# A change to a kernel

A Trainium2 kernel in raw Bass. Each change is traced through the code before it is run; then its result is given, and at the end why.

## The inputs

From the reference program:

~~~python
D_MODEL = 1024
BATCH = 1
SEQ = 512
DEPTH = 2
HEAD_DIM = 64
BLOCK = 128
DIFF_HEADS = 6
DIFF_QK_DIM = HEAD_DIM // 2
DIFF_V_DIM = HEAD_DIM
DIFF_WIDTH = DIFF_HEADS * DIFF_V_DIM
GMLP_GROUPS = 4
GMLP_GROUP_DIM = 64
GMLP_WIDTH = GMLP_GROUPS * GMLP_GROUP_DIM
CHUNK = 128
SWA_HEADS = 6
SWA_KV_HEADS = 2
SWA_GROUP = SWA_HEADS // SWA_KV_HEADS
SWA_WIDTH = SWA_HEADS * HEAD_DIM
WINDOW = 128
MIX_WIDTH = DIFF_WIDTH + GMLP_WIDTH + SWA_WIDTH
IN_SIZES = (DIFF_HEADS * 2 * DIFF_QK_DIM, DIFF_HEADS * 2 * DIFF_QK_DIM, DIFF_WIDTH,
            GMLP_WIDTH, GMLP_WIDTH,
            SWA_WIDTH, SWA_KV_HEADS * HEAD_DIM, SWA_KV_HEADS * HEAD_DIM)
IN_WIDTH = 384 + 384 + 384 + 256 + 256 + 384 + 128 + 128
D_FF = ((-(-8 * D_MODEL // 3) + 255) // 256) * 256
PLE_DIM = 256
N_ATTN_HEADS = DIFF_HEADS + SWA_HEADS
ALIBI_MAX_EXP = 8.0
EPS = 1e-6
NEG_INF = -1e30
RET_HEADS = 4
RET_DK = 128
RET_DV = 128
RET_CHUNK = 128
RET_THETA = 10000.0
DIL_HEADS = 8
DIL_DH = 64
def setup_inputs(seed=0):
    out = dict(first_inputs(seed))
    for name, value in second_inputs(seed + 1).items():
        if name != "x":
            out[name + "_2"] = value
    return out
def setup_inputs(seed=0):
    import zlib
    import numpy as np
    out = dict(_drawn_inputs(seed))
    spreads = {}
    factors = {'lam_q2': 6.723,
     'gmlp_ln_b': 4.587,
     'swa_sinks': 5.18,
     'g_ple_gate': 3.877,
     'ffn_pre_norm_2': 4.539,
     'gla_b_a_2': 5.654,
     'ffn_post_norm_2': 4.741}
    for name, (base, spread) in spreads.items():
        noise = np.random.default_rng([zlib.crc32(name.encode()), seed]).standard_normal(out[name].shape)
        drawn = base * np.exp(spread * noise) if base else spread * noise
        out[name] = __import__('jax').numpy.asarray(drawn.astype(out[name].dtype))
    for name, factor in factors.items():
        out[name] = (out[name] * factor).astype(out[name].dtype)
    return out
~~~

## The kernel

This version passes the check below. Parts that the changes do not touch are left out, as marked.

~~~python
import math
from contextlib import ExitStack
import numpy as np
import concourse.bass as bass
from concourse import mybir
F32 = mybir.dt.float32
F32R = mybir.dt.float32r
I32 = mybir.dt.int32
ACT = mybir.ActivationFunctionType
ALU = mybir.AluOpType
AX = mybir.AxisListType
P = 128
D = 1024
S = 512
# ... lines 15 to 18 left out
FT = 2816 // P
LAYERS = 2
RING = 4
UNIT = 8 * P
PLAIN, PAIRS_ST = 12, 16
BLOCK = UNIT // 2
A11, A12, S1, S3, S2, S4, A22 = range(7)
B11, T1, T2, B21, B22, T3, T4 = range(7)
# ... lines 27 to 34 left out
BACK = (2, 0, 3, 4, 5, 1, 6, 7)
# ... lines 36 to 63 left out
        self.n, self.u0, self.w0, self.e0, self.m0, self.moving = n, u0, w0, e0, m0, moving
def plan():
    u, w, e, m, out = 0, 0, len(LIN), 0, {}
    for name, n, banks, moving in linears():
# ... lines 68 to 74 left out
    at, n = {}, 0
# ... lines 76 to 82 left out
        at[name] = n
# ... lines 84 to 89 left out
def program(nc, x_in, p_in, weights, cols_in, gmlp_in, dist_in, ident_in, rotary_in,
            ret_dil_in, gla_in, wa2_in, y_out):
    lin, UNITS = plan()
    col_at, NCOL = column_layout()
    with ExitStack() as ctx:
# ... lines 95 to 98 left out
        at = {}
# ... lines 100 to 104 left out
        mvh = sb("mvh", [P, KT, S], F32R)
        mvl = sb("mvl", [P, KT, S], F32R)
        big, big_r = sb_shared("big", [P, 28, S], F32R, F32)
        y, y_r = sb_shared("y", [P, KT, S], F32R, F32)
        w_raw = sb("w_raw", [P, RING, UNIT])
        w_hi = sb("w_hi", [P, RING, UNIT], F32R)
        w_lo, w_sum = sb_shared("w_lo", [P, RING, UNIT], F32, F32R)
# ... lines 112 to 151 left out
        banks = [ctx.enter_context(nc.psum_tensor(f"bank{i}", [P, 512], F32)) for i in range(8)]
# ... lines 153 to 157 left out
        w_hi_ready, w_lo_ready, lo_by_dve = sem("w_hi_ready"), sem("w_lo_ready"), sem("lo_by_dve")
        unit_done, half_done = sem("unit_done"), sem("half_done")
        mv_free, mixed_free, mix_in_free = sem("mv_free"), sem("mixed_free"), sem("mix_in_free")
        out_done, last_out = sem("out_done"), sem("last_out")
        bank_free = sem("bank_free")
        mv_hi, mv_lo = sem("mv_hi"), sem("mv_lo")
# ... lines 164 to 171 left out
        silu_done, hidden_ready = sem("silu_done"), sem("hidden_ready")
# ... lines 173 to 206 left out
        st_sum, st_hi, st_lo = sem("st_sum"), sem("st_hi"), sem("st_lo")
        st_prod, st_copy, st_u = sem("st_prod"), sem("st_copy"), sem("st_u")
# ... lines 209 to 212 left out
        def unit_loop(eng, n, body, tail=0):
# ... lines 214 to 413 left out
        FFN = {n: FT * i for i, n in enumerate(("a_ffn_in0", "a_ffn_in1", "b_pre_in0", "b_post_in0", "b_pre_in1",
                                                "b_post_in1"))}
        def ffn_no(name):
            return FFN[name.replace("out", "in")] // FT
        class Pairs:
            def __init__(self, name):
                L, i = lin[name], ffn_no(name)
                self.u0, self.e0, self.i = L.u0, L.e0, i
                self.f0 = FFN[name] + PLAIN // 2
                self.g0 = L.e0 + PLAIN
                self.sum0, self.hi0, self.lo0 = 64 * i, 116 * i, 116 * i
                self.prod0, self.copy0, self.u_0 = 115 * i, 48 * i, PAIRS_ST * i
                self.form0 = 7 * i
                self.loads0 = 32 * (PAIRS_ST // 2) * i
                m = 4 if name[0] == "a" else 0
                wide = lambda t: t.rearrange("p a (b c) -> p (a b) c", c=S // 2)
                late = [wide(t[:, m + j:m + j + 2, :]) for t in (mvh, mvl) for j in (0, 2)]
                def homes(y, big, scr):
                    ys = [wide(y[:, 2 * j:2 * j + 2, :]) for j in range(1, 4)]
                    tail = [wide(big[:, FT + 2 * j:FT + 2 * j + 2, :]) for j in range(3)]
                    return {B11: ys[0], T3: ys[1], T1: ys[2], B21: tail[0], B22: tail[1], T2: tail[2],
                            T4: wide(scr[:, 6:8, :])}
                self.full, self.low = homes(y, big, scr), homes(y_r, big_r, scr_r)
                tabs = [tab_r[:, 1024 * j:1024 * (j + 1)].rearrange("p (a c) -> p a c", c=S // 2) for j in range(2)]
                pair = lambda t: t.rearrange("p (s a) (b c) -> p s (a b) c", s=2, c=S // 2)
                self.normal = [pair(y[:, 2:6, :]), pair(big[:, FT:FT + 4, :])]
                self.high = {B11: wide(scr_r[:, 8:10, :]), T1: tabs[0], T2: tabs[1]}
                self.high.update(zip((B21, B22, T3, T4), late))
            def block(self, of, form, n=1):
                at = (2 * (self.u0 % RING) + form) % 8
                return of[:, at // 2:(at + n + 1) // 2, :].rearrange("p a b -> p (a b)")[
                    :, at % 2 * BLOCK:at % 2 * BLOCK + n * BLOCK]
            def hi(self, form, n=1):
                return self.block(w_hi, form, n)
            def lo(self, form, n=1):
                return self.block(w_lo, form, n)
            def sum(self, form, n=1):
                return self.block(w_sum, form, n)
            def raw(self, p, row, half):
                return w_raw[:, (self.u0 + 2 * (p % 2) + row) % RING, half * BLOCK:(half + 1) * BLOCK]
            def chain_bank(self, p):
                return banks[4 if p % 2 else 6]
            def side_bank(self, p):
                return banks[5 if p % 2 else 7]
# ... lines 458 to 461 left out
        parted = scr[:, 2:4, :]
        fifth = scr[:, 4, :].rearrange("p (a c) -> p a c", c=S // 2)
        DOWN_BEFORE = {"b_mix_in0": "b_pre_out0", "b_mix_in1": "b_pre_out1", "b_pre_in1": "b_post_out0"}
        def hidden_slot(name):
            return 0 if name[0] == "a" else 4
# ... lines 467 to 481 left out
        def _(sp):
            def load(u, slot):
                return sp.dma_start(w_raw[:, slot, :], weights[bass.ds(u, 1), :, :].rearrange("u p n -> p (u n)"))
            sp.dma_start(cols[:, :], cols_in).then_inc(cols_loaded, 16)
            for u in range(RING):
                load(u, u).then_inc(w_loaded[u], 16)
                for k in ((0,), (1,), (2, 3), (4, 5, 6, 7))[u]:
                    sp.dma_start(x[:, k, :], x_in[:, k, :]).then_inc(x_loaded[k], 16)
            sp.dma_start(ident[:, :], ident_in).then_inc(consts, 16)
            def plain(c0, c1, w0, after=None):
                for c in range(c0, min(c0 + RING, c1)) if after else ():
                    sp.wait_ge(st_lo, after.lo0 + 7 * (PAIRS_ST - 1 + (c - c0) // 2) + 2)
# ... lines 494 to 496 left out
                if turns:
                    with sp.Fori(0, turns) as t:
                        for j in range(RING):
                            sp.wait_ge(w_lo_ready, t * RING + c0 - RING + j + 1)
                            load(t * RING + w0 + c0 + j, (c0 + j) % RING).then_inc(w_loaded[(c0 + j) % RING], 16)
                for c in range(c0 + turns * RING, c1):
                    sp.wait_ge(w_lo_ready, c - RING + 1)
                    load(w0 + c, c % RING).then_inc(w_loaded[c % RING], 16)
            def pairs(name):
                L, st = lin[name], Pairs(name)
                def load_pair(t, p):
                    for row in range(2):
                        slot = (L.u0 + 2 * (p % 2) + row) % RING
                        load(t * 4 + L.w0 + PLAIN + 2 * p + row, slot).then_inc(st_loaded[p % 2], 16)
                for p in range(2):
                    sp.wait_ge(w_lo_ready, L.u0 + PLAIN - RING + 2 * p + 2)
                    load_pair(0, p)
                def body(t, p):
                    sp.wait_ge(st_lo, t * 14 + st.lo0 + 7 * (p - 1) + 2)
                    load_pair(t, p)
                with sp.Fori(0, PAIRS_ST // 2 - 1) as t:
                    for j in range(2):
                        body(t, 2 + j)
            c0, after = RING, None
            for name in [n for n in lin if in_pairs(n)]:
                L = lin[name]
                before = Pairs(after) if after else None
                plain(c0, L.u0 + PLAIN, L.w0 - L.u0, before)
                pairs(name)
                c0, after = L.u0 + PLAIN, name
            plain(c0, UNITS, lin[after].w0 - lin[after].u0 + 2 * FT - PLAIN, Pairs(after))
            for half in range(2):
                for k in range(0, KT, 2):
                    sp.wait_ge(y_ready, KT * half + k + 2)
                    sp.dma_start(y_out[:, k:k + 2, HALF[half]], y[:, k:k + 2, HALF[half]]).then_inc(out_stored, 16)
            sp.wait_ge(out_stored, 16 * KT)
        @block.gpsimd
        def _(pool):
            def split(u, slot, pieces=1):
                pool.wait_ge(w_hi_ready, u + 1)
# ... lines 537 to 540 left out
                last.then_inc(w_lo_ready, 1)
            def split_by_dve(n):
                pool.wait_ge(lo_by_dve, n)
                nc.gpsimd.memset(small[:, 312 + n % 8:313 + n % 8], 0.0).then_inc(w_lo_ready, 1)
# ... lines 545 to 727 left out
        def _(act):
# ... lines 729 to 829 left out
            def mixed_to_x(l):
                name, out = f"b_post_in{l}", lin[f"b_mix_out{l}"]
                def moved(k):
                    act.wait_ge(x_ready, XIN[name] + k + 1)
                    nc.scalar.activation(mvh[:, k, :], x[:, k, :], ACT.Copy, scale=col(f"b_post{l}", k)).then_inc(mv_hi, 1)
# ... lines 835 to 847 left out
            def ffn_in(name):
                L, st = lin[name], Pairs(name)
                def silu(s):
                    act.wait_ge(bank_free, L.e0 + s + 1)
                    ring = (s // 2) % 2
                    nc.scalar.activation(s1[:, ring, :], g1[:, ring, :], ACT.Silu).then_inc(silu_done, 1)
                def form_high(form):
                    order = (B11, T1, T2, T3, B22, B21, T4)
                    act.wait_ge(form_sum, st.form0 + order.index(form) + 1)
                    nc.scalar.activation(st.high[form], st.full[form], ACT.Copy).then_inc(form_hi, 1)
                def high(form, src, more=1):
                    nc.scalar.activation(st.hi(form), src, ACT.Copy).then_inc(st_hi, more)
                def raw_high(t, p, form, row, half, more=1):
                    act.wait_ge(st_loaded[p % 2], t * 32 + st.loads0 + 32 * (p // 2 + 1))
                    high(form, st.raw(p, row, half), more)
                def sum_high(t, q, form, more=1):
                    act.wait_ge(st_sum, t * 8 + st.sum0 + 4 * q + (S1, S2, S4, S3).index(form) + 1)
# ... lines 865 to 905 stand in the diff
                        silu(s)
                    if s == 4:
                        form_high(B11)
                    if s == 5:
                        form_high(T1)
                        form_high(T2)
                act.wait_ge(unit_done, L.u0 + 9)
# ... lines 913 to 926 stand in the diff
                period(0, PAIRS_ST - 2)
                period(0, PAIRS_ST - 1)
            def down_high(in_name, i):
                c, st = lin[in_name].u0 + PLAIN + i, Pairs(in_name)
                act.wait_ge(st_prod, st.prod0 + 7 * (PAIRS_ST - 1) + (5, 7, 7, 10)[i])
                weight_hi(c % RING, 16 * (c // RING + 1))
            def ffn_out(name, in_name, tail=0):
                L, f0, slot0 = lin[name], FFN[in_name], hidden_slot(name)
                def cast(t, s):
# ... lines 936 to 949 stand in the diff
                if name == "b_pre_out1":
                    act.dma_start(tab[:, 0:256], gla_in).then_inc(tables, 16)
                    act.dma_start(tab[0:33, 256:768], wa2_in).then_inc(tables, 16)
                if name[0] == "a":
                    l = int(name[-1])
                    act.wait_ge(p_loaded, 16 * (l + 1))
                    nc.scalar.activation(mvh[:, 4:6, :], y[:, 0:2, :], ACT.Copy).then_inc(p_hi, 1)
                def body(t, s):
                    after_unit(L, t, s)
                    cast(t, s + 4)
                unit_loop(act, FT - 4, body)
                for f in range(FT - 4, FT - max(tail, 1)):
                    after_unit(L, 0, f)
            def window_high(l, b):
                act.wait_ge(a_pv, 7 * l + 3 + b + 1)
                if b == 0:
                    act.wait_ge(unit_done, lin[f"a_in{l}"].u0 + 18)
                nc.scalar.activation(window_cat(mvh, b), banks[OUT][:, 0:3 * P].rearrange("p (a b) -> p a b", b=P),
                                     ACT.Copy).then_inc(mv_hi, 1)
            def mixer_slot(n):
# ... lines 970 to 977 left out
                def copy_pt(p):
# ... lines 979 to 982 left out
                    nc.scalar.activation(ptile[:, p % 2, 0:w], banks[(0, 6)[p % 2]][:, 0:w],
                                         ACT.Copy).then_inc(dil_pt_copied, 1)
# ... lines 985 to 988 left out
                if n in DIL_OUT_SLOT:
                    m = DIL_OUT_SLOT[n]
                    act.wait_ge(dil_turned, m + 1)
                    nc.scalar.activation(mvh[:, 4 + m, :], banks[MISC_B][:, :], ACT.Copy).then_inc(mv_hi, 1)
# ... lines 993 to 1250 left out
        def _(dve):
# ... lines 1252 to 1308 left out
            def low_weights(u):
                slot = u % RING
# ... lines 1311 to 1321 left out
            def enter_halves(name, gain, norm, update, beside):
                L = lin[name]
                low_weights(L.u0 + 1)
                def low(k, half):
                    at = part(half)
                    dve.wait_ge(mv_hi, L.m0 + KT * half + k + 1)
                    nc.vector.scalar_tensor_tensor(out=mvl[:, k, at], in0=x[:, k, at], scalar=col(gain, k),
                                                   in1=mvh[:, k, at].bitcast(F32), op0=ALU.mult,
                                                   op1=ALU.subtract).then_inc(mv_lo, 1)
# ... lines 1331 to 1357 left out
            def enter_mixed(l):
                L, gain, mixed = lin[f"b_post_in{l}"], f"b_post{l}", add_mix(l)
                def low(k):
                    dve.wait_ge(mv_hi, L.m0 + k + 1)
                    nc.vector.scalar_tensor_tensor(out=mvl[:, k, :], in0=x[:, k, :], scalar=col(gain, k),
                                                   in1=mvh[:, k, :].bitcast(F32), op0=ALU.mult,
                                                   op1=ALU.subtract).then_inc(mv_lo, 1)
# ... lines 1365 to 1371 left out
            def ffn_in(name):
                L, f0, st = lin[name], FFN[name], Pairs(name)
                def unit(s):
# ... lines 1375 to 1378 left out
                    if s % 2:
                        dve.wait_ge(silu_done, f0 + s // 2 + 1)
                        dve.wait_ge(bank_free, L.e0 + s + 1)
                        nc.vector.tensor_tensor(big[:, s // 2, :], s1[:, ring, :], u1[:, ring, :],
                                                ALU.mult).then_inc(hidden_ready, 1)
# ... lines 1384 to 1394 left out
                def form_low(form):
                    order = (B11, T1, T2, B21, B22, T3, T4)
                    dve.wait_ge(form_hi, st.form0 + order.index(form) + 1)
                    nc.vector.tensor_tensor(st.low[form], st.full[form], st.high[form].bitcast(F32),
                                            ALU.subtract).then_inc(form_lo, 1)
                def low(form, src, more, n=1):
                    nc.vector.tensor_tensor(st.lo(form, n), src, st.hi(form, n).bitcast(F32),
                                            ALU.subtract).then_inc(st_lo, more)
                def high_ready(t, q, n):
                    dve.wait_ge(st_hi, t * 14 + st.hi0 + 7 * q + n)
                def summed(t, q, form, a, b):
                    nc.vector.tensor_tensor(st.sum(form), a, b, ALU.add).then_inc(st_sum, 1)
                def sum_ready(t, q, n):
                    dve.wait_ge(st_sum, t * 8 + st.sum0 + 4 * q + n)
                def product_done(t, p, n):
                    dve.wait_ge(st_prod, t * 14 + st.prod0 + 7 * p + n)
                def first_sum(t, q):
                    summed(t, q, S1, st.raw(q, 1, 0), st.raw(q, 1, 1))
                def second_sum(t, q):
                    sum_ready(t, q, 1)
                    summed(t, q, S2, st.sum(S1), st.raw(q, 0, 0))
                def fourth_sum(t, q):
                    sum_ready(t, q, 2)
                    summed(t, q, S4, st.sum(S2), st.raw(q, 0, 1))
                def third_sum(t, q):
                    summed(t, q, S3, st.raw(q, 0, 0), st.raw(q, 1, 0))
                def hidden(t, p):
                    product_done(t, p + 1, 3)
                    dve.wait_ge(silu_done, t * 2 + st.f0 + p + 1)
                    dve.wait_ge(st_u, t * 2 + st.u_0 + p + 1)
                    dst = big[:, bass.ds(t * 2 + PLAIN // 2 + p, 1), :].rearrange("p a b -> p (a b)")
# ... lines 1426 to 1431 stand in the diff
                    if more:
                        high_ready(t, q, 2)
# ... lines 1434 to 1452 stand in the diff
                                            ALU.add).then_inc(bank_free, 1)
                    if more:
                        fourth_sum(t, q)
                    product_done(t, p, 7)
                    chained = st.chain_bank(p)
                    nc.vector.tensor_tensor(chained[:, S // 2:S], chained[:, 0:S // 2], fifth[:, p % 2, :],
                                            ALU.add).then_inc(st_u, 1)
                    if more:
                        third_sum(t, q)
                        high_ready(t, q, 7)
                        low(S2, st.sum(S2, 2), 2, 2)
                def tail():
# ... lines 1465 to 1472 left out
                    nc.vector.tensor_tensor(full[T1], full[B11], full[T3], ALU.subtract).then_inc(form_sum, 1)
                    unit(5)
                    dve.wait_ge(form_sum, st.form0 + 2)
                    nc.vector.scalar_tensor_tensor(out=full[T2], in0=full[T1], scalar=-1.0, in1=full[B22], op0=ALU.mult,
                                                   op1=ALU.subtract).then_inc(form_sum, 1)
                    nc.vector.tensor_tensor(full[T3], full[B22], full[T3], ALU.subtract).then_inc(form_sum, 3)
                    dve.wait_ge(form_sum, st.form0 + 3)
                    nc.vector.scalar_tensor_tensor(out=full[T4], in0=full[T2], scalar=-1.0, in1=full[B21], op0=ALU.mult,
                                                   op1=ALU.subtract).then_inc(form_sum, 1)
# ... lines 1482 to 1484 left out
                    form_low(T1)
                    form_low(T2)
                    unit(8)
                    high_ready(0, 0, 2)
# ... lines 1489 to 1505 stand in the diff
                        form_low(form)
                    period(0, 0)
                    period(0, 1)
# ... lines 1509 to 1526 stand in the diff
                                            ALU.subtract).then_inc(p_lo, 1)
                for f in range(4, 6):
                    body(0, f)
                with dve.Fori(0, (FT - 6) // RING) as t:
                    for j in range(RING):
                        body(t, 6 + j)
            def window_low(l, b):
                dve.wait_ge(mv_hi, moved(l, f"w{b}") + 1)
                nc.vector.tensor_tensor(window_cat(mvl, b), banks[OUT][:, 0:3 * P].rearrange("p (a b) -> p a b", b=P),
                                        window_cat(mvh, b).bitcast(F32), ALU.subtract).then_inc(mv_lo, 1)
            def mixer_unit(s):
                L, m = lin["b_mix_in0"], B_TILES[s]
                src, i = banks[LIN[s % 4 if s < B_DENSE else s % 2]], s - 4
                dve.wait_ge(unit_done, L.u0 + s + 1)
# ... lines 1541 to 1638 left out
            def attention_slot(l, n):
                def scale_scores(g, c):
                    h = g.heads[c // 2 if g.diff else c]
                    if g.diff:
                        at = c
                        ge(dve, a_exp, ITEMS * l + g.item0 - 4 + c + 1 if g.n else 0)
                        bias, slope, first = diff_dist[:, 384 - g.qb * P:896 - g.qb * P], diff_slopes[h], 3e38
                    else:
# ... lines 1647 to 1651 left out
                        bias, slope, first = swa_dist[:, c0:c0 + g.w], swa_slopes[h], neg_sinks[:, h:h + 1]
# ... lines 1653 to 1878 left out
            def gla_low(t):
                dve.wait_ge(mv_hi, lin["b_mix_out1"].m0 + t + 1)
                nc.vector.tensor_tensor(mvl[:, t, :], big[:, GR + t, :], mvh[:, t, :].bitcast(F32),
                                        ALU.subtract).then_inc(mv_lo, 1)
            def gla_unit(s):
                L, m = lin["b_mix_in1"], G_TILES[s]
                dve.wait_ge(unit_done, L.u0 + s + 1)
                nc.vector.tensor_tensor(big[:, m, :], banks[LIN[s if s < RING else s % 2]][:, :], rstd_b[:, :],
                                        ALU.mult).then_inc(bank_free, 1)
                if s == 0:
                    dve.wait_ge(bank_free, L.e0 + 1)
# ... lines 1890 to 1909 left out
            for l in range(LAYERS):
# ... lines 1911 to 1921 left out
                dve.wait_ge(y_scaled, 11 * l + 8)
                mixed = post(f"a_mix{l}")
                def second_taken(k):
                    if k == 5:
# ... lines 1926 to 1932 stand in the diff
                                            ALU.mult).then_inc(y_taken, 1)
                rstd_ready(f"a_ffn_out{l}")
                dve.wait_ge(y_taken, 8 * (l + 1))
                enter(f"a_gate{l}", f"a_gate{l}", post(f"a_ffn{l}"))
                rstd(f"a_gate{l}")
                L = lin[f"a_gate{l}"]
                def gate_taken(i):
# ... lines 1940 to 1942 left out
                    else:
                        dve.wait_ge(unit_done, L.u0 + k + 1)
# ... lines 1945 to 1973 left out
                    enter_halves("a_in1", "a_pre1", "a_ple0", post("a_ple0", "a_ple0"), second_taken)
            update = None
            for l in range(LAYERS):
# ... lines 1977 to 1983 stand in the diff
                    nc.vector.tensor_copy(rstd_b[:, :], banks[BCAST][:, :]).then_inc(rstd_spread, 1)
                    dve.wait_ge(rstd_spread, 1)
                    for s in range(B_DENSE):
# ... lines 1987 to 1989 left out
                    retention_tail()
                else:
                    rstd("b_mix_in1")
# ... lines 1993 to 1999 stand in the diff
                dve.wait_ge(last_out, KT * half + j + 1)
                nc.vector.scalar_tensor_tensor(out=x[:, k, at], in0=banks[BACK[k]][:, at], scalar=0.5,
                                               in1=x[:, k, at], op0=ALU.mult, op1=ALU.add).then_inc(x_ready, 1)
# ... lines 2003 to 2024 left out
        def _(pe):
            def three(bank, slot, tile, k, first, last, half=None, again=False):
                hi, lo = w_hi[:, slot, tile * P:(tile + 1) * P], w_lo[:, slot, tile * P:(tile + 1) * P]
                at = part(half)
                nc.tensor.matmul(bank[:, at], hi, mvh[:, k, at], start=first, stop=False, skip_group_check=again)
                nc.tensor.matmul(bank[:, at], hi, mvl[:, k, at], start=False, stop=False, skip_group_check=again)
                return nc.tensor.matmul(bank[:, at], lo, mvh[:, k, at], start=False, stop=last, skip_group_check=again)
            def low_last(bank, u, tiles, last, half=None):
                slot, at = u % RING, part(half)
# ... lines 2034 to 2037 left out
                pe.wait_ge(w_lo_ready, u + 1)
# ... lines 2039 to 2042 left out
            def wide(name):
                L = lin[name]
                mixed = name.startswith("b_mix_out")
                def body(t, s):
                    slot = (L.u0 + s) % RING
                    pe.wait_ge(w_lo_ready, t * RING + L.u0 + s + 1)
                    bank = mix_bank(int(name[-1]), s) if mixed else banks[LIN[s % 4]]
                    if not mixed:
                        pe.wait_ge(bank_free, t * RING + L.e0 + s - 3)
                    for k in range(8):
                        last = three(bank, slot, k, k, k == 0, k == 7)
                    last.then_inc(unit_done, 1)
# ... lines 2055 to 2104 left out
            def from_x(name, beside=None, units=None, after=None):
                L, body = wide(name)
                half, m0 = None, L.m0
# ... lines 2108 to 2141 left out
                if name in SPLIT_PRE:
# ... lines 2143 to 2158 left out
                    half, m0 = 1, m0 + KT
# ... lines 2160 to 2182 left out
                if name in SPLIT_PRE:
                    done = RING + 1
                    pe.wait_ge(w_hi_ready, L.u0 + done)
                    pe.wait_ge(bank_free, L.e0 + done - 4)
                    low_last(banks[LIN[RING % 4]], L.u0 + RING, range(KT), True).then_inc(unit_done, 1)
                if in_pairs(name):
                    rest(L, body, done, 1)
                    s = L.n - 1
                    pe.wait_ge(w_lo_ready, L.u0 + s + 1)
                    pe.wait_ge(bank_free, L.e0 + s - 3)
                    for i in range(KT):
                        k = (hidden_slot(name) + i) % KT
                        last = three(banks[LIN[s % 4]], (L.u0 + s) % RING, k, k, i == 0, i == KT - 1)
                        if i == 3:
                            last.then_inc(mv_free, 1)
                    last.then_inc(unit_done, 1)
# ... lines 2199 to 2208 left out
            def paired_units(name):
                L, st = lin[name], Pairs(name)
                def product(t, p, bank, weight, n_hi, n_lo, form, begin, more=1):
                    if p == 0:
                        order = (B11, T1, T2, B21, B22, T3, T4)
                        pe.wait_ge(form_hi, st.form0 + order.index(form) + 1)
                        pe.wait_ge(form_lo, st.form0 + order.index(form) + 1)
                    pe.wait_ge(st_hi, t * 14 + st.hi0 + 7 * p + n_hi)
                    high, low = st.high[form], st.low[form]
                    for k in range(4):
                        w = st.hi(weight)[:, k * P:(k + 1) * P]
                        nc.tensor.matmul(bank, w, high[:, k, :], start=(begin and k == 0), stop=False,
                                         skip_group_check=True)
                        nc.tensor.matmul(bank, w, low[:, k, :], start=False, stop=False, skip_group_check=True)
                    pe.wait_ge(st_lo, t * 14 + st.lo0 + 7 * p + n_lo)
                    for k in range(4):
                        w = st.lo(weight)[:, k * P:(k + 1) * P]
                        last = nc.tensor.matmul(bank, w, high[:, k, :], start=False, stop=(k == 3),
                                                skip_group_check=True)
# ... lines 2228 to 2234 stand in the diff
                def period(t, p):
                    chained, left, right = (st.chain_bank(p)[:, 0:S // 2], st.side_bank(p)[:, 0:S // 2],
                                            st.side_bank(p)[:, S // 2:S])
                    if p == 1:
                        pe.wait_ge(bank_free, st.g0)
                    elif p:
# ... lines 2241 to 2260 stand in the diff
                    body(0, i)
                turns = (L.n - tail - done - head) // RING
                if turns:
                    with pe.Fori(0, turns) as t:
                        for j in range(RING):
                            body(t, done + head + j)
            def last_mixed(l):
                L, i = lin[f"b_mix_out{l}"], KT - 1
                pe.wait_ge(w_lo_ready, L.u0 + i + 1)
                for k in range(KT):
                    last = three(mix_bank(l, i), (L.u0 + i) % RING, k, k, k == 0, k == KT - 1)
                    if k == RING - 1:
                        last.then_inc(mixed_free, 1)
                last.then_inc(unit_done, 1)
            def gla_out():
                L, body = wide("b_mix_out1")
                def of_cat(j, k):
                    last = three(mix_bank(1, j), (L.u0 + j) % RING, k, k, k == 0, k == KT - 1)
                    if k == KT - 1:
                        last.then_inc(unit_done, 1)
                pe.wait_ge(gla_normed, 2 * GLA_H)
                pe.wait_ge(state_ready, 7 * GLA_H)
                for k in range(KT - 3):
                    pe.wait_ge(mv_lo, L.m0 + k + 1)
                    for j in range(min(k, RING)):
                        of_cat(j, k)
                    if k < RING:
                        pe.wait_ge(w_lo_ready, L.u0 + k + 1)
                        for i in range(k + 1):
                            of_cat(k, i)
                for j in range(RING):
                    for k in range(KT - 3, KT):
                        if j == 0:
                            pe.wait_ge(mv_lo, L.m0 + k + 1)
                        of_cat(j, k)
                for i in range(RING, KT - 1):
                    if i == RING:
                        pe.wait_ge(bank_free, lin["b_mix_in1"].e0 + 25)
                    body(0, i)
# ... lines 2300 to 2320 stand in the diff
                        body(t, 2 + j)
                if name[0] == "b" and name != "b_post_out1":
                    for f in range(FT - 4, FT):
                        body(0, f)
                    return
                for f in (FT - 4, FT - 3):
                    body(0, f)
                pe.wait_ge(w_lo_ready, L.u0 + FT)
                pe.wait_ge(mv_lo, L.m0 + FT)
# ... lines 2330 to 2332 left out
                for n in range(8):
                    for f in (FT - 2, FT - 1):
                        last = three(banks[BACK[n]], (L.u0 + f) % RING, n, f % 4, False, f == FT - 1)
                        if n == 7:
                            last.then_inc(unit_done, 1)
# ... lines 2338 to 2355 left out
            def ple_tile(l, n):
                L = lin[f"a_ple_up{l}"]
                i, n4 = n // 4, n % 4
                if n4 == 0:
                    pe.wait_ge(w_lo_ready, L.u0 + i + 1)
                    pe.wait_ge(p_lo, l + 1)
                if n < 4:
                    pe.wait_ge(y_taken, 8 * l + BACK.index(LIN[n]) + 1)
# ... lines 2364 to 2676 left out
            def attention_tail(l):
# ... lines 2678 to 2685 left out
                def product(i, k, half):
                    if k == 0 and half == 0:
                        pe.wait_ge(w_lo_ready, out.u0 + i + 1)
                    n = i + 3 * half
                    if k == 0 and half:
                        pe.wait_ge(y_scaled, 11 * l + BACK_A.index(BACK_A[n]) + 1)
                    return three(banks[BACK_A[n]], (out.u0 + i) % RING, k, k, k == 0, k == KT - 1, half)
                halves(f"a_out{l}", product)
            def gate_units(l):
                L = lin[f"a_gate{l}"]
                def product(i, k, half):
                    if k == 0 and half == 0:
                        pe.wait_ge(w_lo_ready, L.u0 + i + 1)
                    n = i + 3 * half
                    if k == 0:
                        pe.wait_ge(bank_free, L.e0 + n - 3)
                    return three(banks[LIN[n % 4]], (L.u0 + i) % RING, k, k, k == 0, k == KT - 1, half)
# ... lines 2703 to 2840 left out
            for l in range(LAYERS):
                from_x(f"b_pre_in{l}", after=None if l else "a_ple1")
                down(f"b_pre_out{l}")
                if l == 0:
# ... lines 2845 to 2848 left out
                    body = wide("b_mix_out0")[1]
# ... lines 2850 to 2897 left out
    at, n = column_layout()
# ... lines 2899 to 2977 left out
~~~

## The check

Each version is built for the chip and then run in the instruction-level simulator with its race detector on. The run must end, and the outputs must be finite and agree with the reference within bounds. A version can fail by a data race, a semaphore race, a deadlock, NaN or inf, wrong values, a read of memory that it has not written, or a refusal by the build. The simulator fills memory that was never written with NaN and refuses most reads of bytes that still belong to an earlier tile. The race detector takes semaphore waits and drains, with what follows from them, as order. Queue order serves between TensorE's matmuls and transposes, except in the row-tile case below; on another engine it does not order a compute instruction's write after an earlier compute instruction's read, whatever the distance. It also counts as data races, when nothing orders them, two engines on one PSUM bank and 32-partition quadrant, reads included; two matmuls from different row tiles of one tiling mode into one bank and quadrant; and two Pool instructions in which different Q7 cores both read or both write the same 16 partitions, the cores being counted from each operand's start partition. A wait on an engine's compute instruction covers its earlier compute instructions. Most reads of SBUF or PSUM bytes last written under another tensor's name are refused, padding included.

## Change 1, to the kernel above

~~~diff
--- before.py
+++ after.py
@@ -865,41 +865,65 @@
                     high(form, st.sum(form), more)
                 def product_done(t, p, n):
                     act.wait_ge(st_prod, t * 14 + st.prod0 + 7 * p + n)
+                def sixth_copy(t, p):
+                    product_done(t, p, 4)
+                    nc.scalar.activation(parted[:, p % 2, S // 2:S], st.chain_bank(p)[:, 0:S // 2],
+                                         ACT.Copy).then_inc(st_copy, 1)
+                def down_cast(i):
+                    act.wait_ge(hidden_ready, FFN[name] + i + 1)
+                    nc.scalar.activation(mvh[:, hidden_slot(name) + i, :], big[:, i, :], ACT.Copy).then_inc(mv_hi, 1)
                 def period(t, p):
                     q = p + 1
                     product_done(t, p, 1)
                     if p == 0:
+                        act.wait_ge(hidden_ready, st.f0 - 1)
+                    elif p == 1:
                         act.wait_ge(hidden_ready, st.f0)
                     else:
                         ge(act, bank_free, t * 2 + st.g0 + p - 1)
                     nc.scalar.activation(parted[:, p % 2, 0:S // 2], st.chain_bank(p)[:, 0:S // 2],
                                          ACT.Copy).then_inc(st_copy, 1)
-                    sum_high(t, p, S3)
+                    if p == 0:
+                        form_high(T3)
+                        form_high(T4)
+                    else:
+                        sum_high(t, p, S3)
                     if q < PAIRS_ST:
                         raw_high(t, q, A11, 0, 0)
                     product_done(t, p, 2)
                     if p >= 2:
                         act.wait_ge(st_u, t * 2 + st.u_0 + p - 1)
                     nc.scalar.activation(fifth[:, p % 2, :], st.side_bank(p)[:, S // 2:S], ACT.Copy).then_inc(st_copy, 1)
+                    if p == 0:
+                        sixth_copy(t, p)
                     if q < PAIRS_ST:
                         sum_high(t, q, S1)
+                    else:
+                        down_cast(2)
                     if p:
                         product_done(t, p, 3)
                     raw_high(t, p, A22, 1, 1, 1 if q < PAIRS_ST else 3)
-                    product_done(t, p, 4)
-                    nc.scalar.activation(parted[:, p % 2, S // 2:S], st.chain_bank(p)[:, 0:S // 2],
-                                         ACT.Copy).then_inc(st_copy, 1)
+                    if p:
+                        sixth_copy(t, p)
                     if q < PAIRS_ST:
                         sum_high(t, q, S2)
                         product_done(t, p, 5)
                         raw_high(t, q, A12, 0, 1)
                     else:
+                        down_cast(3)
                         down_high(name, 0)
                     act.wait_ge(bank_free, t * 2 + st.g0 + p + 1)
                     g = g1[:, p % 2, :]
                     nc.scalar.activation(g, g, ACT.Silu).then_inc(silu_done, 1)
                     if q < PAIRS_ST:
                         sum_high(t, q, S4)
+                    if q == PAIRS_ST - 1:
+                        act.wait_ge(mv_free, st.i + 1)
+                        down_cast(0)
+                        down_cast(1)
+                def first_high(form, n, more=1):
+                    act.wait_ge(st_sum, st.sum0 + n)
+                    high(form, st.sum(form), more)
                 for s in range(8):
                     after_unit(L, 0, s)
                     if s % 2 == 0:
@@ -913,14 +937,15 @@
                 raw_high(0, 0, A11, 0, 0, 2)
                 silu(8)
                 act.wait_ge(unit_done, L.u0 + 10)
-                sum_high(0, 0, S1)
+                first_high(S1, 1)
+                first_high(S3, 2)
                 silu(10)
-                sum_high(0, 0, S2, 2)
+                first_high(S2, 3, 2)
                 raw_high(0, 0, A12, 0, 1)
-                sum_high(0, 0, S4)
+                first_high(S4, 4)
                 act.wait_ge(unit_done, L.u0 + PLAIN)
-                for form in (B21, B22, T3, T4):
-                    form_high(form)
+                form_high(B21)
+                form_high(B22)
                 period(0, 0)
                 period(0, 1)
                 pair_loop(act, 2, PAIRS_ST - 2, period)
@@ -936,14 +961,8 @@
                     act.wait_ge(hidden_ready, t * RING + f0 + s + 1)
                     src = big[:, bass.ds(t * RING + s, 1), :].rearrange("p a b -> p (a b)")
                     nc.scalar.activation(mvh[:, slot0 + s % 4, :], src, ACT.Copy).then_inc(mv_hi, 1)
-                act.wait_ge(mv_free, ffn_no(name) + 1)
-                cast(0, 0)
                 for i in range(1, 4):
                     down_high(in_name, i)
-                    if i < 3:
-                        cast(0, i)
-                    if i == 2:
-                        cast(0, 3)
                 if name == "b_pre_out0":
                     act.dma_start(tab[:, :], ret_dil_in).then_inc(tables, 16)
                     act.dma_start(y[:, 0:4, :], rotary_in).then_inc(tables, 16)
@@ -1426,6 +1445,11 @@
                     nc.vector.scalar_tensor_tensor(out=dst, in0=st.chain_bank(p)[:, :], scalar=-1.0,
                                                    in1=g1[:, p % 2, :], op0=ALU.mult,
                                                    op1=ALU.mult).then_inc(hidden_ready, 1)
+                def down_low(i):
+                    dve.wait_ge(mv_hi, lin[name.replace("in", "out")].m0 + i + 1)
+                    at = hidden_slot(name) + i
+                    nc.vector.tensor_tensor(mvl[:, at, :], big[:, i, :], mvh[:, at, :].bitcast(F32),
+                                            ALU.subtract).then_inc(mv_lo, 1)
                 def period(t, p):
                     q = p + 1
                     more = q < PAIRS_ST
@@ -1434,19 +1458,30 @@
                         low(A11, st.raw(q, 0, 0), 1)
                         product_done(t, p, 2)
                         first_sum(t, q)
+                    else:
+                        down_low(0)
+                        down_low(1)
                     if p:
                         hidden(t, p - 1)
-                    high_ready(t, q, 4)
-                    low(A22, st.raw(p, 1, 1), 1 if more else 2)
+                        high_ready(t, q, 4)
+                        low(A22, st.raw(p, 1, 1), 1 if more else 2)
                     if more:
                         product_done(t, p, 4)
                         second_sum(t, q)
                         sum_ready(t, q, 2)
-                        low(S1, st.sum(S1, 2), 2, 2)
+                        if p:
+                            low(S1, st.sum(S1, 2), 2, 2)
+                        else:
+                            high_ready(t, q, 3)
+                            low(S1, st.sum(S1), 1)
+                            high_ready(t, q, 4)
+                            low(A22, st.raw(p, 1, 1), 2)
                         high_ready(t, q, 6)
                         low(A12, st.raw(q, 0, 1), 1)
                     else:
                         low(S3, st.sum(S3), 2)
+                        down_low(2)
+                        down_low(3)
                     product_done(t, p, 6)
                     dve.wait_ge(st_copy, t * 6 + st.copy0 + 3 * p + 3)
                     nc.vector.tensor_tensor(g1[:, p % 2, :], st.side_bank(p)[:, :], parted[:, p % 2, :],
@@ -1489,17 +1524,17 @@
                     low(A11, st.raw(0, 0, 0), 2)
                     unit(9)
                     first_sum(0, 0)
-                    third = lambda: third_sum(0, 0)
-                    high_ready(0, 0, 3)
+                    third_sum(0, 0)
                     dve.wait_ge(unit_done, L.u0 + 11)
                     second_sum(0, 0)
-                    fourth_sum(0, 0)
-                    third()
-                    low(S1, st.sum(S1), 2)
+                    dve.wait_ge(st_sum, st.sum0 + 3)
+                    summed(0, 0, S4, st.sum(S2), st.raw(0, 0, 1))
+                    high_ready(0, 0, 4)
+                    low(S1, st.sum(S1, 2), 2, 2)
                     unit(10)
-                    high_ready(0, 0, 6)
+                    high_ready(0, 0, 7)
                     low(A12, st.raw(0, 0, 1), 1)
-                    high_ready(0, 0, 7)
+                    high_ready(0, 0, 8)
                     low(S2, st.sum(S2, 2), 2, 2)
                     unit(11)
                     for form in (B21, B22, T3, T4):
@@ -1509,18 +1544,15 @@
                     pair_loop(dve, 2, PAIRS_ST - 2, period)
                     period(0, PAIRS_ST - 2)
                     period(0, PAIRS_ST - 1)
+                    hidden(0, PAIRS_ST - 1)
                 tail()
-                return lambda: hidden(0, PAIRS_ST - 1)
-            def ffn_out(name, last_up):
+            def ffn_out(name):
                 L, slot0 = lin[name], hidden_slot(name)
                 def body(t, s):
                     dve.wait_ge(mv_hi, t * RING + L.m0 + s + 1)
                     src = big[:, bass.ds(t * RING + s, 1), :].rearrange("p a b -> p (a b)")
                     nc.vector.tensor_tensor(mvl[:, slot0 + s % 4, :], src, mvh[:, slot0 + s % 4, :].bitcast(F32),
                                             ALU.subtract).then_inc(mv_lo, 1)
-                for f in range(4):
-                    body(0, f)
-                last_up()
                 if name[0] == "a":
                     dve.wait_ge(p_hi, int(name[-1]) + 1)
                     nc.vector.tensor_tensor(mvl[:, 4:6, :], y[:, 0:2, :], mvh[:, 4:6, :].bitcast(F32),
@@ -1926,7 +1958,8 @@
                         dve.wait_ge(y_scaled, 11 * (l + 1))
                 enter_halves(f"a_ffn_in{l}", f"a_pre_ffn{l}", f"a_out{l}", mixed, second_taken)
                 rstd(f"a_ffn_in{l}")
-                ffn_out(f"a_ffn_out{l}", ffn_in(f"a_ffn_in{l}"))
+                ffn_in(f"a_ffn_in{l}")
+                ffn_out(f"a_ffn_out{l}")
                 for n in range(KT):
                     dve.wait_ge(sq_ready, SQ[f"a_ffn_out{l}"] + n + 1)
                     nc.vector.tensor_scalar(y[:, n, :], banks[BACK[n]][:, :], col(f"a_post_ffn{l}", n), None,
@@ -1977,7 +2010,8 @@
                 if l:
                     enter("b_pre_in1", "b_pre1", update)
                 rstd(f"b_pre_in{l}")
-                ffn_out(f"b_pre_out{l}", ffn_in(f"b_pre_in{l}"))
+                ffn_in(f"b_pre_in{l}")
+                ffn_out(f"b_pre_out{l}")
                 enter(f"b_mix_in{l}", f"b_mix{l}", add_down(f"b_pre_out{l}"))
                 if l == 0:
                     rstd_ready("b_mix_in0")
@@ -1993,7 +2027,8 @@
                     gla()
                 enter_mixed(l)
                 rstd(f"b_post_in{l}")
-                ffn_out(f"b_post_out{l}", ffn_in(f"b_post_in{l}"))
+                ffn_in(f"b_post_in{l}")
+                ffn_out(f"b_post_out{l}")
                 update = add_down(f"b_post_out{l}")
             def last_sum(half, j):
                 at, k = HALF[half], LAST_ORDER[half][j]
@@ -2228,7 +2263,7 @@
                     last.then_inc(st_prod, more)
                 def fourth(t, p, more=1):
                     pe.wait_ge(st_u, t * 2 + st.u_0 + p + 1)
-                    product(t, p + 1 if p else 0, st.chain_bank(p)[:, 0:S // 2], A22, 4 if p else 11, 2 if p else 9, T4,
+                    product(t, p + 1 if p else 0, st.chain_bank(p)[:, 0:S // 2], A22, 4 if p else 11, 2 if p else 11, T4,
                             False, more)
                 def copied(t, p, n):
                     pe.wait_ge(st_copy, t * 6 + st.copy0 + 3 * p + n)
@@ -2241,20 +2276,53 @@
                         pe.wait_ge(hidden_ready, t * 2 + st.f0 + p - 1)
                         pe.wait_ge(bank_free, t * 2 + st.g0 + p - 1)
                     product(t, p, chained, A11, 2, 1, B11, True)
-                    product(t, p, right, S1, 3, 4, T1, True, 1 if p else 2)
+                    product(t, p, right, S1, 3, 2 if p == 1 else 4, T1, True, 1 if p else 2)
                     if p:
                         fourth(t, p - 1)
                     copied(t, p, 1)
-                    product(t, p, chained, S2, 5, 7, T2, False)
+                    product(t, p, chained, S2, 5 if p else 6, 7, T2, False)
                     copied(t, p, 2)
-                    product(t, p, left, A12, 6, 5, B21, False)
-                    product(t, p, right, S4, 7, 7, B22, False)
+                    product(t, p, left, A12, 6 if p else 7, 5, B21, False)
+                    product(t, p, right, S4, 7 if p else 8, 7, B22, False)
                     copied(t, p, 3)
-                    product(t, p, chained, S3, 8, 11, T3, False)
+                    product(t, p, chained, S3, 8 if p else 4, 11 if p else 4, T3, False)
                 for p in range(2):
                     period(0, p)
                 pair_loop(pe, 2, PAIRS_ST, period)
-                fourth(0, PAIRS_ST - 1, 3)
+                down_first(name.replace("in", "out"), lambda: fourth(0, PAIRS_ST - 1, 3))
+            def down_first(name, fourth_last):
+                L, st, at = lin[name], Pairs(name.replace("out", "in")), hidden_slot(name)
+                slot = L.u0 % RING
+                def high(n):
+                    w = w_hi[:, slot, n * P:(n + 1) * P]
+                    nc.tensor.matmul(banks[BACK[n]][:, :], w, mvh[:, at, :], start=True, stop=False)
+                    nc.tensor.matmul(banks[BACK[n]][:, :], w, mvl[:, at, :], start=False, stop=False)
+                def low(n):
+                    return nc.tensor.matmul(banks[BACK[n]][:, :], w_lo[:, slot, n * P:(n + 1) * P], mvh[:, at, :],
+                                            start=False, stop=False)
+                pe.wait_ge(w_hi_ready, L.u0 + 1)
+                pe.wait_ge(mv_lo, L.m0 + 1)
+                high(0)
+                high(1)
+                pe.wait_ge(w_lo_ready, L.u0 + 1)
+                low(0)
+                low(1)
+                for n in (2, 5):
+                    high(n)
+                    low(n)
+                fourth_last()
+                pe.wait_ge(hidden_ready, st.f0 + PAIRS_ST - 1)
+                high(6)
+                low(6)
+                pe.wait_ge(bank_free, L.e0 - 1)
+                high(7)
+                low(7)
+                pe.wait_ge(bank_free, L.e0)
+                high(4)
+                low(4)
+                pe.wait_ge(hidden_ready, st.f0 + PAIRS_ST)
+                high(3)
+                low(3).then_inc(unit_done, 1)
             def rest(L, body, done, tail=0):
                 head = (L.n - tail - done) % RING
                 for i in range(done, done + head):
@@ -2300,21 +2368,15 @@
                 last_mixed(1)
             def down(name):
                 L = lin[name]
-                def body(t, s, first=False):
+                def body(t, s):
                     slot = (L.u0 + s) % RING
                     pe.wait_ge(w_lo_ready, t * RING + L.u0 + s + 1)
                     pe.wait_ge(mv_lo, t * RING + L.m0 + s + 1)
-                    st = Pairs(name.replace("out", "in"))
                     for n in range(8):
-                        if first and BACK[n] in (4, 6):
-                            pe.wait_ge(hidden_ready, st.f0 + PAIRS_ST - (BACK[n] == 6))
-                        if first and BACK[n] in (5, 7):
-                            pe.wait_ge(bank_free, L.e0 - (BACK[n] == 7))
-                        last = three(banks[BACK[n]], slot, n, hidden_slot(name) + s % 4, first, s == FT - 1)
+                        last = three(banks[BACK[n]], slot, n, hidden_slot(name) + s % 4, False, s == FT - 1)
                         if s == FT - 1 and n < 7:
                             last.then_inc(out_done, 1)
                     last.then_inc(unit_done, 1)
-                body(0, 0, True)
                 body(0, 1)
                 with pe.Fori(0, (FT - 6) // RING) as t:
                     for j in range(RING):
~~~

### Trace

1. Hunks in order.
- ACT `period`: adds `sixth_copy` and `down_cast`. Period 0 waits `hidden_ready` at `st.f0 - 1`, does `form_high(T3)`, `form_high(T4)` in place of the S3 high, and copies sixth before S1. Casts 0, 1 go to period 14; casts 2, 3 go to period 15. `first_high` is added.
- ACT preamble: order becomes S1, S3, S2, A12, S4; of B21, B22, T3 and T4 only B21 and B22 are formed before period 0.
- ACT `ffn_out`: casts 0 to 3 and the `mv_free` wait are removed.
- DVE `period`: adds `down_low`. In period 0, the A22 low moves behind the S1 low, and S1 is lowered alone.
- DVE preamble: S1, S3, S2, S4 sums; lows of S1 with S3 together.
- DVE `ffn_out` and its callers: first four bodies and `last_up` are removed; `hidden` for period 15 moves into `ffn_in`.
- PE `fourth`, `period`: new constants for `st_hi` and `st_lo`. `down_first` replaces `body(0, 0, True)` in `down`.
- SP and Pool: no hunk.

2. Does `st_hi` still count right? Relative to `hi0`, the preamble gives A11 2, S1 3, S3 4, S2 6, A12 7, S4 8. Period 0 gives A11 9, S1 10, A22 11, S2 12, A12 13, S4 14; period 1 gives S3 15, A11 16, S1 17, A22 18. PE asks at p=0 for 2, 3, 6, 7, 8 and 4, and `fourth` asks for 11. At p=1 it asks 7+2, 7+3, 7+5, 7+6, 7+7, 7+8. In period 15 S3 is 113 and A22 adds 3, which is 116, the stride in `hi0`. All agree.

3. Does `st_sum` hold up for the reordered preamble? DVE writes S1 (1), S3 (2), S2 (3) behind `sum_ready(t, q, 1)`, then S4 (4) behind `dve.wait_ge(st_sum, st.sum0 + 3)`. ACT's `first_high` asks 1, 2, 3, 4 in the same sense. `low(S1, st.sum(S1, 2), 2, 2)` overwrites S1, which `second_sum` read; the wait at 3 orders that, and `high_ready(0, 0, 4)` covers ACT's reads. `low(S2, ...)` waits for 8, which ACT reaches only behind `st_sum` 4. Slots: S1 and S3 lie in ring offset 1, free behind `unit(9)`; S2 and S4 lie in offset 2, behind `dve.wait_ge(unit_done, L.u0 + 11)`. These accesses are ordered.

4. Now `st_lo`, with every consumer. Relative to `lo0`, the preamble gives A11 2, S1 and S3 4, A12 5, S2 and S4 7.
- Old period 0: A11 8, A22 9, S1 with S3 11, A12 12, S2 14.
- New period 0: A11 8, S1 9 (`low(S1, st.sum(S1), 1)`), A22 11 (`low(A22, st.raw(p, 1, 1), 2)`), A12 12, S2 14.
- Period 1: A11 15, A22 16, S1 with S3 18.

PE follows: S1 at p=1 asks 7+2 = 9, `fourth` for p=0 asks 11, and S3 at p=0 asks 4.

5. The other printed consumer is SP: `sp.wait_ge(st_lo, t * 14 + st.lo0 + 7 * (p - 1) + 2)` followed by `load_pair(t, p)`. The first trip is t=0, p=2, so the wait is for `lo0 + 9`. The load then fills slots `(L.u0 + 0) % RING` and `(L.u0 + 1) % RING`, the slots of pair 0, since `2 * (p % 2)` is 0.

Does anything still read pair 0 when the count is 9? In the old order 9 was the A22 low of pair 0, the last reader of that raw data. In the new order 9 is the completion of the low of S1 for pair 1. Next on DVE come `high_ready(t, q, 4)` and `low(A22, st.raw(p, 1, 1), 2)` with p=0. That reads `w_raw[:, (u0 + 1) % RING, BLOCK:2*BLOCK]`, exactly the second half of row 1 that SP is allowed to reload.

6. Could another wait hold the load back? `load_pair` is two `dma_start` calls on `w_raw` with only `.then_inc(st_loaded[p % 2], 16)`; `body` has that single wait. Earlier waits in `pairs` are on `w_lo_ready` for pairs 0 and 1. So the DMA write has no order with the DVE read. ACT has the same exposure: `raw_high(t, p, A22, 1, 1, ...)` reads the same block at `st_hi` 11, while DVE's S1 low needs only `high_ready(t, q, 3)`, which is 10. At 9 on `st_lo`, that ACT read is also not proved done.

The middle trip p=3 asks for 16, which is period 1's A22 low, still the right instruction. A later t adds 14 and stays right, so only the first reload of each FFN is wrong. It happens for every `Pairs` name.

7. Deadlock around T3 and T4? DVE's `form_low` loop waits for `form_hi` 6 and 7, which ACT gives in period 0 behind `product_done(t, p, 1)`. PE's A11 product needs only B11 and `st_lo` 1, already present. `hidden_ready` at `f0 - 1` is met by `unit(9)`. It closes without a cycle.

8. Tail: `down_cast(0)`, `down_cast(1)` in period 14 wait on `mv_free`, as the removed lines did. Hidden slots 0..3 or 4..7 lie opposite the `late` blocks. `down_low(0)` precedes period 15's `product_done(t, p, 6)`, and PE's `down_first` comes after period 15, so `mv_lo` can be met. `hidden(0, PAIRS_ST - 1)` wants `st_prod` 115, given by `fourth` with `more=3` before PE waits for the last `hidden_ready`. Pool's split lines are left out.

9. Ranking. The constants on PE were moved to the new `st_lo` order, but SP's reload wait was not. The unordered pair is the SP DMA write of pair 2 against the DVE (and ACT) reads of pair 0's A22. It exists on every schedule because no wait links them, and it arises in the first FFN. In time the DMA might land late enough to leave values right (the Trainium skill gives a DMA about 2 µs of fixed cost), but that is not an order. The forecast is a data race on `w_raw`.

Verdict before the run: it fails with a data race (chance of passing: 4 in 100).

### Result

The version failed with a data race.

~~~text
RaceCondition: Single-core race (core 0)
WRITE(w_raw) without proper synchronization with prior op READ(w_raw) which is Activation instruction #281, but this WRITE is only synchronized with Activation instructions through #280. The current op is SDMA packets on HWDGE queue of SP (qSPDynamicHW) engines 0,1,2,3,4,5,6,7,8,9,10,11,12,13,14,15 (#53 on engine 0).
Prior Instruction I-2763 : ACT Activation wait:S[st_loaded0]>=32 out=[dt.float32r@w_hi_set+1024:[[4096, 128], [1, 512]]] in=[dt.float32@w_raw_set+3584:[[4096, 128], [1, 512]], 0, 1, 0] func=ActivationFunctionType.Copy  update:S[st_hi]++1
Current Instruction I-153 :  SP DMACopy out=[dt.float32@w_raw_set+3072:[[4096, 128], [1, 1024]], R64[SP_bcreg0_lo:SP_bcreg0_hi]] in=[dt.float32@in_weights_set:R[SP_tmp_151][[1024, 128], [1, 1024]], R64[SP_bcreg0_lo:SP_bcreg0_hi]] queue=qSPDynamicHW mode=Copy oob_is_err=True cce_op=AluOpType.bypass single_packet=False ant_dge_precooked=True  update:S[st_loaded0]+=16
~~~

## Trying a fix

Step 5 found this pair, and step 6 the reported reader: Activation #281 (I-2763) is pair 0's A22 `raw_high`, and SP's I-153 reloads that slot through `st_loaded0`. The first reload wait must ask `lo0 + 11`, the moved A22 low, which itself waits for `st_hi` 11.

~~~diff
--- before.py
+++ after.py
@@ -513,5 +513,5 @@
                     load_pair(0, p)
                 def body(t, p):
-                    sp.wait_ge(st_lo, t * 14 + st.lo0 + 7 * (p - 1) + 2)
+                    sp.wait_ge(st_lo, t * 14 + st.lo0 + 7 * (p - 1) + (4 if p == 2 else 2))
                     load_pair(t, p)
                 with sp.Fori(0, PAIRS_ST // 2 - 1) as t:
~~~

At 11 the A22 low of pair 0 is complete, and with it, through `high_ready(t, q, 4)`, ACT's last raw read. On later even trips the wait covers the S1 and S3 low of the same period, which needs nothing from the pair being loaded, so no cycle arises. The odd trips and the waits in `plain` still name A22. The remaining risk is a second race in left-out scratch aliases or in the new tail. Chance of passing: 84 in 100.

The patched version passed the check.

The run confirms that with the wait at `lo0` + 11 the reported race is gone and no second fault shows; the patched version was not run on a chip. The patch cures the fault but adds more order than needed. On the six later trips with `p == 2`, the old wait, `lo0` + 9 plus 14 for each trip, already names the A22 low, so the reload now also waits for the S1 and S3 low. Peeling the first trip would avoid that extra order.

## Why change 1 failed

The rule, from the check's statement, is that only semaphore waits and drains, with what follows from them, order a DMA's write after an engine's read. Before the change, count 9 was the A22 low of pair 0, issued behind `high_ready(t, q, 4)`, so one wait covered the last reads of DVE and ACT.

A chip is exposed too. The Trainium skill's DMA page says that the DMA engines wait on no semaphore themselves, and DVE's A22 low may still be reading when the data lands (not run).

The trace in hindsight. The forecast of the trace was right for the right cause. Steps 5 and 6 decided it, and they hold. Steps 4 and 5 promise every printed consumer of `st_lo` but overlook one: SP's `plain` waits for `after.lo0` + 107 and + 114. Those still name the A22 lows of periods 14 and 15, so nothing had to be mended there. Step 7 says that PE's A11 product needs only B11 and `st_lo` 1; it also waits for `st_hi` 2, which ACT gives in the preamble, so the step's finding stands.

The message names ACT's read, which step 6 gave beside DVE's; the DVE pair is not in the message. Step 8's closings on the tail are borne out by the patched version, which keeps those lines, as far as the simulator goes.

To carry over. When a change reorders the increments of a counting semaphore, list every waiter on every engine, DMA reload waits included, and recount which instruction each constant now names in every trip, above all in the first and last ones, where the order can differ from the steady loop.
